# Mixer block with state-space scan, forgetting attention, spatial gating and projections

A Trainium2 kernel in raw Bass, and a series of changes to it. Each change is traced through the code, then its result is given.

The kernel streams weight tiles from DRAM in the order listed by `stream_order`, through three slots of `W`, and splits each one not tagged `"ada"` into a float32r high part (`WH`) and low part (`WL`). `project` and `seq_project` form each product on TensorE as three matmuls (high by high, high by low, low by high) into PSUM banks. Vector, scalar and pool work such as the state-space scan, the attention and the normalisation is written as Python generators in `beside`, which `pump` advances between weight chunks. `op` and `dma` return a ticket of a semaphore and a count, and later operations wait on the tickets passed to `op`, `quiet` or `dma`. SBUF addresses are fixed by hand with `at`, so buffers of different phases share bytes, and the tickets, with the order of each engine's queue, order their reuse.

## The inputs

The reference program's inputs, by name, type and shape:

~~~text
x: float32 [1, 512, 2048]
norm_g: float32 [1, 2048]
w_in: float32 [1, 2048, 14336]
conv_w: float32 [1, 3, 2048]
w_out_a: float32 [1, 2048, 2048]
a_re: float32 [1, 64, 64]
a_im: float32 [1, 64, 64]
log_dt: float32 [1, 64]
b_re: float32 [1, 64, 64, 16]
b_im: float32 [1, 64, 64, 16]
c_re: float32 [1, 64, 16, 64]
c_im: float32 [1, 64, 16, 64]
d_skip: float32 [1, 64, 16]
w_glu: float32 [1, 1024, 1024]
b_glu: float32 [1, 1024]
w_out_b: float32 [1, 1024, 2048]
w_o: float32 [1, 2048, 2048]
final_g: float32 [2048]
c_2: float32 [1, 2048]
norm_g_2: float32 [1, 2048]
w_ada_2: float32 [1, 2048, 6144]
b_ada_2: float32 [1, 6144]
w_in_2: float32 [1, 2048, 7184]
ln_v_g_2: float32 [1, 1024]
ln_v_b_2: float32 [1, 1024]
w_s_2: float32 [1, 8, 128, 128]
b_s_2: float32 [1, 8, 128]
b_f_2: float32 [1, 16]
w_out_2: float32 [1, 2048, 2048]
final_g_2: float32 [2048]
~~~

## The kernel

This version passes the check below. Parts that the changes do not touch are left out, as marked.

~~~python
from collections import deque
import numpy as np
import concourse.bass as bass
from concourse import mybir
F32 = mybir.dt.float32
F32R = mybir.dt.float32r
I32 = mybir.dt.int32
ALU = mybir.AluOpType
ACT = mybir.ActivationFunctionType
AX = mybir.AxisListType.X
S = 512
EPS = 1e-6
KB = 1024
BASE = 16512
MAGIC = 12582912.0
NW = 3
NB = 3
AHEAD = 2
PARAMS = [
    "xT", "w1", "wg", "wa", "wb", "wo", "w2", "wvv", "wf", "w3", "ada", "cols", "are", "aim", "ldt",
    "bstk", "cre", "cim", "wsT", "bsb",
]
COLS = [("g1", 16), ("fg", 16), ("g2", 16), ("fg2", 16), ("cw", 48), ("bglu", 8), ("dsk", 8),
        ("bada", 48), ("c2", 16), ("lng", 8), ("lnb", 8), ("bf", 1)]
class Flow:
    def __init__(self, engines, sems):
        self.engines = engines
        self.sems = sems
        self.count = {e: 0 for e in sems}
        self.seen = {e: {} for e in engines}
# ... lines 31 to 43 left out
    def op(self, eng, fn, *after):
        self._wait(eng, after)
        fn(self.engines[eng]).then_inc(self.sems[eng], 1)
        self.count[eng] += 1
        return self.sems[eng], self.count[eng]
    def quiet(self, eng, fn, *after):
        self._wait(eng, after)
        fn(self.engines[eng])
    def dma(self, slot, fn, *after):
        self._wait("sp", after)
        fn(self.engines["sp"]).then_inc(slot[0], 16)
        slot[1] += 16
        return slot[0], slot[1]
def stream_order(t):
    out = []
    def tiles(tag, w, m):
        for c in range(w.shape[1]):
            out.append((tag, w[m, c]))
    for m in range(8):
        tiles("u", t["w1"], 64 + m)
    for m in range(8):
        tiles("zb", t["w1"], 72 + m)
    for m in range(32):
        tiles("gate", t["w1"], 80 + m)
    n = 0
    for c in range(16):
        for part in (0, 2, 1, 3):
            for kc in range(2):
                out.append(("a", t["w1"][16 * part + c, kc]))
                if n % 20 < 16 and n < 120:
                    out.append(("ada", t["ada"][n // 20, n % 20]))
                n += 1
    for m in range(16):
# ... lines 77 to 99 left out
def program(nc, t, out):
    sem_names = ["pe", "act", "dve", "pool"]
    fl = Flow({"pe": nc.tensor, "act": nc.scalar, "dve": nc.vector, "pool": nc.gpsimd, "sp": nc.sync},
              {e: nc.alloc_semaphore("s_" + e) for e in sem_names})
    op, quiet = fl.op, fl.quiet
    def slot(name):
        return [nc.alloc_semaphore("d_" + name), 0]
    def at(name, kb, shape, dt=F32):
        return nc.alloc_sbuf_tensor_at(name, shape, dt, offset=BASE + int(kb * KB))
    bank = [nc.alloc_psum_tensor(f"bank{i}", [128, 512], F32) for i in range(8)]
    free = [[] for _ in range(8)]
    scratch = {n: nc.dram_tensor("scr_" + n, [k, 128, 512], F32, kind="Internal").ap()
               for n, k in (("zb", 8), ("ga", 16), ("gb", 16), ("x1", 16))}
    hH, hL = at("hH", 0, [128, 16, 512], F32R), at("hL", 32, [128, 16, 512], F32R)
    MA = at("MA", 0, [128, 16, 512])
# ... lines 115 to 117 left out
    QA = at("QA", 0, [65, 2, 2, 512])
    KA = at("KA", 8, [65, 2, 2, 512])
    PR = at("PR", 16, [128, 4, 512])
    PT = at("PT", 24, [128, 4, 512])
    WS = at("WS", 0, [128, 8, 128])
    BSB = at("BSB", 4, [128, 8, 128])
    CON = at("CON", 8, [128, 8, 128])
    SQ = at("SQ", 12, [128, 1024])
    MX = at("MX", 16, [128, 2, 512])
    YF = at("YF", 32, [128, 16, 512])
    X2 = at("X2", 0, [128, 16, 512])
    AH, AL = at("AH", 64, [128, 16, 512], F32R), at("AL", 96, [128, 16, 512], F32R)
    XS = at("XS", 96, [128, 16, 512])
    BH, BL = at("BH", 64, [128, 8, 512], F32R), at("BL", 80, [128, 8, 512], F32R)
    mH = at("mH", 96, [128, 16, 512], F32R)
    h2H, h2L = at("h2H", 64, [128, 16, 512], F32R), at("h2L", 96, [128, 16, 512], F32R)
    yH, yL = at("yH", 64, [128, 16, 512], F32R), at("yL", 96, [128, 16, 512], F32R)
    CB = at("CB", 64, [128, 2, 32, 32])
    CR = at("CR", 72, [128, 2, 32, 16])
    SM = at("SM", 76, [128, 32, 32])
    E0 = at("E0", 80, [128, 2, 32, 32])
    W0 = at("W0", 88, [128, 2, 32, 16])
    BRAW = at("BRAW", 92, [96, 2, 2, 128])
    BSTK = at("BSTK", 94, [96, 2, 2, 128], F32R)
    URAW = at("URAW", 96, [96, 2, 512])
    USTK = at("USTK", 100, [96, 2, 512], F32R)
    TAB = at("TAB", 104, [128, 2, 2, 512])
    V = at("V", 112, [128, 4, 512])
    HH = at("HH", 120, [128, 2, 2, 512])
    YK = at("YK", 64, [128, 16, 512])
    W = at("W", 128, [128, NW, 1024])
    WH, WL = at("WH", 140, [128, NB, 1024], F32R), at("WL", 152, [128, NB, 1024], F32R)
    U = at("U", 164, [128, 8, 512])
    VV = at("VV", 164, [128, 4, 1024])
    SO = at("SO", 180, [128, 2, 512])
    SI = at("SI", 184, [128, 2, 512])
    T = at("T", 188, [128, 4, 512])
    CV = at("CV", 196, [128, 514])
    ACC = at("ACC", 198.25, [128, 1024])
    RS = at("RS", 198.25, [128, 2, 512])
    ncol = sum(n for _, n in COLS)
    PC = at("PC", 202.25, [128, ncol])
    ONE = at("ONE", 203.25, [128, 128])
    IDT = at("IDT", 203.75, [128, 128])
    CAU = at("CAU", 204.25, [128, 128])
    MOD = at("MOD", 204.75, [128, 48])
    SC = at("SC", 205, [128, 16])
    ST = at("ST", 205.25, [128, 80])
    NF = at("NF", 205.75, [16, 512])
# ... lines 167 to 174 left out
    ada = {"n": 0, "acc": None, "free": None}
    def fetch(i):
        if i < len(order):
            src = order[i][1]
            landed[i] = fl.dma(wsl[i % NW], lambda e, i=i, src=src: e.dma_start(W[:, i % NW, :], src),
                               wfree.get(i - NW))
# ... lines 181 to 196 left out
            def reduce(cb=cb, m=m):
                for q in range(8):
                    mm = op("pe", lambda e: e.matmul(bank[3][:, q:q + 1], ACC[:, q * 128:(q + 1) * 128],
                                                     ONE[:, 0:1], start=True, stop=True), m, free[3])
                k0 = cb * 8
                free[3] = [op("dve", lambda e: e.tensor_tensor(MOD[:, k0:k0 + 8], bank[3][:, 0:8],
                                                               col["bada"][:, k0:k0 + 8], ALU.add), mm)]
                ada["free"] = free[3]
                ada["mod"] = free[3]
            ada["due"] = (state["use"] + 3, reduce)
    def prepare():
        i = state["next"]
        if i >= len(order):
            return False
        state["next"] += 1
        if order[i][0] == "ada":
            ada_chunk(i)
        else:
            n = state["split"]
            state["split"] += 1
            b = n % NB
            w, wh, wl = W[:, i % NW, :], WH[:, b, :], WL[:, b, :]
            mh = op("act", lambda e: e.activation(wh, w, ACT.Copy), landed[i], used.get(n - NB))
            who = "pool" if low_on["every"] and n % low_on["every"] == 0 else "dve"
            ml = op(who, lambda e: e.tensor_tensor(wl, w, wh.bitcast(F32), ALU.subtract),
                    mh, landed[i], used.get(n - NB))
            wfree[i] = [mh, ml]
            parts[n] = (b, [mh, ml])
        fetch(i + NW)
        return True
    def chunk():
        n = state["use"]
        state["use"] += 1
        if "due" in ada and ada["due"][0] <= n:
            ada.pop("due")[1]()
        while state["split"] <= n + AHEAD and prepare():
            pass
        return n, parts[n][0], parts[n][1]
    beside = deque()
    debt = [0.0]
    def pump(budget):
        debt[0] += budget
        while beside and debt[0] > 0:
            try:
                debt[0] -= next(beside[0])
            except StopIteration:
                beside.popleft()
        if not beside:
            debt[0] = 0.0
    def drain_beside():
        while beside:
            pump(1.0)
    BUDGET = {"v": 0.0}
    def project(b, nch, XH, XL, ready):
        for kc in range(nch):
            n, s, m = chunk()
            for k8 in range(8):
                k = 8 * kc + k8
                wh, wl = WH[:, s, 128 * k8:128 * k8 + 128], WL[:, s, 128 * k8:128 * k8 + 128]
                first, last = k == 0, k == 8 * nch - 1
                quiet("pe", lambda e, wh=wh, k=k, first=first: e.matmul(bank[b][:, :], wh, XH[:, k, :],
                                                                        start=first, stop=False),
                      m, ready[k], free[b] if first else None)
                quiet("pe", lambda e, wh=wh, k=k: e.matmul(bank[b][:, :], wh, XL[:, k, :],
                                                           start=False, stop=False))
                def lo(e, wl=wl, k=k, last=last):
                    return e.matmul(bank[b][:, :], wl, XH[:, k, :], start=False, stop=last)
                if k8 == 7:
                    mark = op("pe", lo)
                else:
                    quiet("pe", lo)
            used[n] = mark
            if kc < nch - 1:
                pump(BUDGET["v"])
        return mark
    ring = {"n": 0}
    def next_bank():
        ring["n"] += 1
        return ring["n"] % 3
    def split(H, L, src, after, war=None):
        mh = op("act", lambda e: e.activation(H, src, ACT.Copy), after, war)
        ml = op("dve", lambda e: e.tensor_tensor(L, src, H.bitcast(F32), ALU.subtract), mh, after, war)
        return [mh, ml]
    d_par = slot("par")
    pc = fl.dma(d_par, lambda e: e.dma_start(PC[:, :], t["cols"]))
    one = op("pool", lambda e: e.memset(ONE[:, :], 1.0))
    z1 = op("pool", lambda e: e.memset(IDT[:, :], 0.0))
    z2 = op("pool", lambda e: e.memset(CAU[:, :], 0.0))
    idt = op("pool", lambda e: e.affine_select(out=IDT[:, :], in_=IDT[:, :], compare_op=ALU.not_equal,
                                               fill=1.0, base=0, pattern=[[-1, 128]],
                                               channel_multiplier=1), z1)
    cau = op("pool", lambda e: e.affine_select(out=CAU[:, :], in_=CAU[:, :], compare_op=ALU.is_ge,
                                               fill=-1e30, base=0, pattern=[[-1, 128]],
                                               channel_multiplier=1), z2)
    dx = [slot(f"x{i}") for i in range(8)]
    xin = [fl.dma(dx[i], lambda e, i=i: e.dma_start(XS[:, 2 * i:2 * i + 2, :],
                                                    t["xT"][2 * i:2 * i + 2].rearrange("k p s -> p k s")))
           for i in range(8)]
    for i in range(NW):
        fetch(i)
    d_ssm = [slot(f"ssm{i}") for i in range(3)]
    def token_sums(x, b, *after):
        for q in range(4):
            mm = op("pe", lambda e: e.matmul(bank[b][:, q:q + 1], x[:, 128 * q:128 * q + 128], ONE[:, 0:1],
                                             start=True, stop=True), free[b], one, *after)
        return mm
    def inv_rms(i, b, mm, pre=None, times=None):
        r, v, y = R4(i), R4(4), R4(5)
        m = op("dve", lambda e: e.tensor_scalar(v, bank[b][:, 0:4], 1.0 / 2048, EPS if pre is None else 0.0,
                                                ALU.mult, ALU.add), mm)
        free[b] = [m]
        if pre is not None:
            m = op("dve", lambda e: e.tensor_tensor(v, v, pre, ALU.mult), m)
            m = op("dve", lambda e: e.tensor_tensor(v, v, pre, ALU.mult), m)
            m = op("dve", lambda e: e.tensor_scalar(v, v, EPS, None, ALU.add), m)
        m = op("act", lambda e: e.activation(y, v, ACT.Sqrt), m)
        m = op("dve", lambda e: e.reciprocal(r, y), m)
        m = op("dve", lambda e: e.tensor_tensor(y, r, r, ALU.mult), m)
        m = op("dve", lambda e: e.tensor_tensor(y, y, v, ALU.mult), m)
# ... lines 316 to 320 left out
    def spread(i, b, *after):
        for q in range(4):
            mm = op("pe", lambda e: e.matmul(bank[b][:, 128 * q:128 * q + 128],
                                             R4(i)[:, q:q + 1].to_broadcast([128, 128]), IDT[:, :],
                                             start=True, stop=True), free[b], idt, *after)
        return mm
    def R4(i):
        return ST[:, 56 + 4 * i:60 + 4 * i]
# ... lines 329 to 352 left out
    def dv(fn, *after):
        dve_last[0] = op("dve", fn, dve_last[0], *after)
        return dve_last[0]
    def ts(o, a, s1, s2, o0, o1=None, *after):
        if o1 is None:
            return dv(lambda e: e.tensor_scalar(o, a, s1, None, o0), *after)
        return dv(lambda e: e.tensor_scalar(o, a, s1, s2, o0, o1), *after)
    def tt(o, a, b, o0, *after):
        return dv(lambda e: e.tensor_tensor(o, a, b, o0), *after)
    def stt(o, a, s, b, o0, o1, *after):
        return dv(lambda e: e.scalar_tensor_tensor(out=o, in0=a, scalar=s, in1=b, op0=o0, op1=o1), *after)
# ... lines 364 to 379 left out
    def sm(i):
        return SM[:, i, :]
    SMI = at("SMI", 76 + 3.75, [128, 32], I32)
# ... lines 383 to 498 left out
    def ssm_tiles():
        mag = ssm["mag"]
        tabfree, hfree, tab, hm = [None] * 2, [None] * 2, {}, {}
        bufree = [None, None]
        bu, stk = {}, {}
        dstk, dstb = [slot(f"stk{i}") for i in range(2)], [slot(f"stb{i}") for i in range(2)]
        rawfree, stkfree = [None, None], [None, None]
        def table(j):
# ... lines 507 to 515 left out
            P = "pool"
            m = op(P, lambda e: e.tensor_tensor(c, er, wr, ALU.mult), ssm["turn"], tabfree[b])
            m2 = op(P, lambda e: e.tensor_tensor(x1_, ei, wi, ALU.mult), tab.get(j - 1))
            m = op(P, lambda e: e.tensor_tensor(c, c, x1_, ALU.subtract), m, m2)
            m3 = op(P, lambda e: e.tensor_tensor(s, er, wi, ALU.mult))
            m4 = op(P, lambda e: e.tensor_tensor(x2_, ei, wr, ALU.mult))
            tab[j] = op(P, lambda e: e.tensor_tensor(s, s, x2_, ALU.add), m3, m4)
        def stack(j):
            ut, i, s = j // 4, j % 4, j % 2
            for z in range(3):
                du = fl.dma(dstk[s], lambda e: e.dma_start(URAW[32 * z:32 * z + 32, s, :],
                                                           U[32 * i:32 * i + 32, ut, :]),
                            uready[ut], rawfree[s], xs_free)
            db = fl.dma(dstb[s], lambda e: e.dma_start(BRAW[:, s, :, :], t["bstk"][j]), rawfree[s], xs_free)
            mu = op("act", lambda e: e.activation(USTK[:, s, :], URAW[:, s, :], ACT.Copy), du, stkfree[s])
            mb = op("act", lambda e: e.activation(BSTK[:, s, :, :], BRAW[:, s, :, :], ACT.Copy), db, stkfree[s])
            ul, bl = USTK[0:32, s, :], BSTK[64:96, s, :, :]
            m1 = op("pool", lambda e: e.tensor_tensor(ul, URAW[0:32, s, :], ul.bitcast(F32), ALU.subtract), mu)
            m2 = op("dve", lambda e: e.tensor_tensor(bl, BRAW[64:96, s, :, :], bl.bitcast(F32), ALU.subtract), mb)
            rawfree[s] = [m1, m2]
            stk[j] = [m1, m2, mu, mb]
        def products(j):
            b = 4 + 2 * (j % 2)
            s = j % 2
            for z in range(2):
                bu[j] = op("pe", lambda e: e.matmul(bank[b + z][:, :], BSTK[:, s, z, :], USTK[:, s, :],
                                                    start=True, stop=True), stk[j], bufree[j % 2])
            stkfree[s] = bu[j]
        def readout(j):
            ut, i = j // 4, j % 4
            o = bank[3][32 * i:32 * i + 32, :]
            quiet("pe", lambda e: e.matmul(o, CB[:, 0, j, :], HH[:, j % 2, 0, :], start=True, stop=False),
                  hm[j], ssm["cb"], free[3])
            hfree[j % 2] = op("pe", lambda e: e.matmul(o, CB[:, 1, j, :], HH[:, j % 2, 1, :],
                                                       start=False, stop=True))
        def skip_term(ut):
            m = op("dve", lambda e: e.scalar_tensor_tensor(out=U[:, ut, :], in0=U[:, ut, :],
                                                           scalar=col["dsk"][:, ut:ut + 1], in1=bank[3][:, :],
                                                           op0=ALU.mult, op1=ALU.add), hfree[1])
            free[3] = [m]
            ssm["y"][ut] = m
# ... lines 557 to 561 left out
        for j in range(32):
# ... lines 563 to 572 left out
            yield 1.2
            c2 = op("dve", lambda e: e.tensor_tensor(v[2], c, bi, ALU.mult))
            d = op("dve", lambda e: e.tensor_tensor(v[3], s, br, ALU.mult))
            bufree[j % 2] = d
            yield 1.2
            a = op("dve", lambda e: e.tensor_tensor(v[0], v[0], v[1], ALU.add), a, b)
            b = op("dve", lambda e: e.tensor_tensor(v[2], v[2], v[3], ALU.subtract), c2, d)
            yield 1.2
            rb = mag[:, j:j + 1].to_broadcast([128, 512])
            a = op("dve", lambda e: e.tensor_tensor_scan(v[1], rb, v[0], 0.0, ALU.mult, ALU.add), a)
            yield 1.1
            b = op("dve", lambda e: e.tensor_tensor_scan(v[3], rb, v[2], 0.0, ALU.mult, ALU.add), b)
            yield 1.1
            if j >= 1 and j % 4 == 0:
                skip_term(j // 4 - 1)
                yield 0.6
            hr, hi = HH[:, j % 2, 0, :], HH[:, j % 2, 1, :]
            c2 = op("dve", lambda e: e.tensor_tensor(v[0], c, v[1], ALU.mult), a)
            d = op("dve", lambda e: e.tensor_tensor(v[2], s, v[3], ALU.mult), b)
            yield 1.2
            f = op("dve", lambda e: e.tensor_tensor(hr, v[0], v[2], ALU.subtract), c2, d, hfree[j % 2])
            f = op("dve", lambda e: e.tensor_tensor(v[0], s, v[1], ALU.mult), f)
            g = op("dve", lambda e: e.tensor_tensor(v[2], c, v[3], ALU.mult))
            tabfree[j % 2] = g
            yield 1.8
            hm[j] = op("dve", lambda e: e.tensor_tensor(hi, v[0], v[2], ALU.add), f, g)
            dve_last[0] = hm[j]
            yield 3.5
            debt[0] += 2.9
            readout(j)
        yield 3.0
        skip_term(7)
    BUDGET["v"] = 3.2
    beside.append(ssm_params())
    for m in range(8):
        b = next_bank()
        mk = project(b, 2, hH, hL, hready)
        uready[m] = op("act", lambda e, m=m, b=b: e.activation(U[:, m, :], bank[b][:, :], ACT.Copy), mk)
        free[b] = [uready[m]]
        pump(BUDGET["v"])
    drain_beside()
    beside.append(ssm_tiles())
    BUDGET["v"] = 4.1
    low_on["every"] = 3
# ... lines 617 to 619 left out
    def spill(func, b, mk, dst):
        i = so_n[0] % 2
        so_n[0] += 1
        m = op("act", lambda e: e.activation(SO[:, i, :], bank[b][:, :], func), mk, so_free[i], acc)
        free[b] = [m]
        so_free[i] = fl.dma(so[i], lambda e: e.dma_start(dst, SO[:, i, :]), m)
        return so_free[i]
    stored = {}
# ... lines 628 to 655 left out
        def w(i, c=c):
            return col["cw"][:, 16 * i + c:16 * i + c + 1]
# ... lines 658 to 676 left out
    def yb_parts():
        gl = []
        for i in range(8):
            gl.append(op("act", lambda e, i=i: e.activation(U[:, i, :], U[:, i, :], ACT.Gelu_apprx_tanh),
                         ssm["y"][i]))
        yield 4.0
        for i in range(8):
            ybready[i] = split(ybH[:, i, :], ybL[:, i, :], U[:, i, :], gl[i], mk_h)
            yield 1.2
# ... lines 686 to 690 left out
    def load(src, after=None):
        i = si_n[0] % 2
        si_n[0] += 1
        return i, SI[:, i, :], fl.dma(si[i], lambda e: e.dma_start(SI[:, i, :], src), after, si_free[i])
# ... lines 695 to 766 left out
    r1 = inv_rms(0, 3, m1)
    r2 = inv_rms(1, 4, m2, pre=R4(0), times=R4(0))
    free[5] = ssm_done
    sp2, sp1 = spread(1, 4, r2), spread(0, 5, r1)
    rc2 = op("act", lambda e: e.activation(RS[:, 1, :], bank[4][:, :], ACT.Copy), sp2)
    h2ready, tf = [], [None] * 4
    for k in range(16):
        o = T[:, k % 4, :]
        sh = MOD[:, k:k + 1]
        m = op("dve" if k % 2 == 0 else "pool",
               lambda e: e.tensor_tensor(o, YK[:, k, :], RS[:, 1, :], ALU.mult), rc2, yk[k], tf[k % 4], s1, s2)
        mh = op("act", lambda e: e.activation(h2H[:, k, :], o, ACT.Identity, bias=sh), m, mk_b)
        ml = op("dve", lambda e: e.scalar_tensor_tensor(out=h2L[:, k, :], in0=o, scalar=sh,
                                                        in1=h2H[:, k, :].bitcast(F32), op0=ALU.add,
                                                        op1=ALU.subtract), mh, m, mk_o)
        h2ready.append([mh, ml])
        tf[k % 4] = [mh, ml]
    h2_all = tf
# ... lines 785 to 787 left out
    def residual():
        rc1 = op("act", lambda e: e.activation(RS[:, 0, :], bank[5][:, :], ACT.Copy), sp1)
        free[5] = [rc1]
        for k in range(16):
            x = X1[:, k, :]
            m = op("dve", lambda e: e.scalar_tensor_tensor(out=x, in0=x, scalar=col["fg"][:, k:k + 1],
                                                           in1=RS[:, 0, :], op0=ALU.mult, op1=ALU.mult),
                   rc1, x1raw[k], q2, yk[k])
            x1out[k % 2] = fl.dma(dx1[k % 2], lambda e: e.dma_start(scratch["x1"][k], x), m, x1out[k % 2])
            yield 0.6
    WF = at("WF", 164, [128, 16, 16])
    WFH, WFL = at("WFH", 165, [128, 16, 16], F32R), at("WFL", 166, [128, 16, 16], F32R)
    dwf = slot("wf")
    wf = fl.dma(dwf, lambda e: e.dma_start(WF[:, :, :], t["wf"]), mk_g)
    wfp = split(WFH[:, :, :], WFL[:, :, :], WF[:, :, :], wf, mk_g)
    fps = bank[3][0:16, :]
    for k in range(16):
        f_, l_ = k == 0, k == 15
        quiet("pe", lambda e, k=k, f_=f_: e.matmul(fps, WFH[:, k, :], h2H[:, k, :],
                                                   start=f_, stop=False), wfp, h2ready[k], free[3])
        quiet("pe", lambda e, k=k: e.matmul(fps, WFH[:, k, :], h2L[:, k, :], start=False, stop=False))
        if l_:
            fm = op("pe", lambda e, k=k: e.matmul(fps, WFL[:, k, :], h2H[:, k, :], start=False, stop=True))
        else:
            quiet("pe", lambda e, k=k: e.matmul(fps, WFL[:, k, :], h2H[:, k, :], start=False, stop=False))
    EI = at("EI", 196, [16, 512], I32)
    nf = {}
    def forget():
        x, a, b_, c_ = (T[0:16, i, :] for i in range(4))
        n16, e16 = RS[0:16, 0, :], RS[0:16, 1, :]
        bf = col["bf"][0:16, 0:1]
        m = ts(x, fps, bf, None, ALU.add, None, fm, h2_all)
        free[3] = [m]
        stt(a, x, -1.0, x, ALU.mult, ALU.min)
        yield 1.0
        yield from exp_steps(b_, a, n16, c_, EI[:, :])
        yield 8.0
        ts(a, b_, 2.0, None, ALU.add)
        dv(lambda e: e.reciprocal(a, a))
        tt(a, a, b_, ALU.mult)
        tt(c_, a, a, ALU.mult)
        yield 3.0
        ts(b_, c_, 1.0 / 15, None, ALU.mult)
        for n in (13, 11, 9, 7, 5, 3):
            stt(b_, b_, 1.0 / n, c_, ALU.add, ALU.mult)
            yield 0.7
        stt(b_, b_, 1.0, a, ALU.add, ALU.mult)
        ts(x, x, 0.0, None, ALU.min)
        stt(x, b_, -2.0, x, ALU.mult, ALU.add)
        yield 2.0
        ts(x, x, -1.0, None, ALU.mult)
        ones = ONE[0:16, 0:1].to_broadcast([16, 512])
        nf["m"] = dv(lambda e: e.tensor_tensor_scan(NF[:, :], ones, x, 0.0, ALU.mult, ALU.add))
        yield 1.6
    def seq_project(half, dst, func, war):
        bs = [0, 1, 2, 7]
        for kc in range(8):
            n, s, m = chunk()
            for k2 in range(2):
                k = 2 * kc + k2
                wh, wl = WH[:, s, 512 * k2:512 * k2 + 512], WL[:, s, 512 * k2:512 * k2 + 512]
                for q in range(4):
                    b = bs[q]
                    o = slice(128 * q, 128 * q + 128)
                    quiet("pe", lambda e, b=b, o=o, k=k, wh=wh: e.matmul(bank[b][:, :], h2H[:, k, o], wh,
                                                                         start=k == 0, stop=False),
                          m, h2ready[k], free[b] if k == 0 else None)
                    quiet("pe", lambda e, b=b, o=o, k=k, wl=wl: e.matmul(bank[b][:, :], h2H[:, k, o], wl,
                                                                         start=False, stop=False))
                    mark = op("pe", lambda e, b=b, o=o, k=k, wh=wh: e.matmul(bank[b][:, :], h2L[:, k, o], wh,
                                                                             start=False, stop=k == 15))
                    if k == 15:
                        ev = op("act", lambda e, b=b, q=q: e.activation(
                            dst[:, q, 512 * half:512 * half + 512], bank[b][:, :], func), mark, war)
                        free[b] = [ev]
            used[n] = mark
            pump(BUDGET["v"])
        return ev
    free[6] = free[7] = ssm_done
    BUDGET["v"] = 3.0
    beside.append(residual())
    beside.append(forget())
    seq_project(0, VV, ACT.Copy, fm)
    vb = seq_project(1, VV, ACT.Copy, fm)
    drain_beside()
    dka = [slot(f"ka{i}") for i in range(2)]
    qa1 = op("pool", lambda e: e.memset(QA[64:65, :, :, :], 1.0), x1out)
    att_free = [None, None]
    prfree = [None]
    ptfree = [None]
    AB = [4, 5, 6, 7]
    yready = {}
    stat = {"n": 0}
    finished = set()
    def attend(j, ready, gate):
        buf = j % 2
        osum = None
        for hh in range(2):
# ... lines 886 to 889 left out
            for q in range(4):
                w = 128 * (q + 1)
                b = AB[q]
                mm = op("pe", lambda e, q=q, w=w, b=b: e.matmul(bank[b][:, 0:w], QA[p, buf, hh, 128 * q:128 * q + 128],
                                                                KA[p, buf, hh, 0:w], start=True, stop=True),
                        ready, free[b])
                den.append(mm)
            if hh == 1:
                att_free[buf] = mm
            probs = []
            for q in range(4):
# ... lines 901 to 951 left out
        yield 0.7
    gate_free = [None, None]
    BUDGET["v"] = 3.2
    for j in range(8):
        buf = j % 2
        b = next_bank()
        mk = project(b, 2, h2H, h2L, h2ready)
        while j >= 2 and j - 2 not in finished:
            pump(1.0)
        ms = []
        for hh in range(2):
            ms.append(op("act", lambda e, b=b, hh=hh: e.activation(QA[0:64, buf, hh, :], bank[b][64 * hh:64 * hh + 64, :],
                                                                   ACT.Copy, scale=0.125),
                         mk, att_free[buf], qa1, x1out))
        free[b] = [ms[-1]]
        pump(BUDGET["v"])
        b = next_bank()
        mk = project(b, 2, h2H, h2L, h2ready)
        for hh in range(2):
            ms.append(op("act", lambda e, b=b, hh=hh: e.activation(KA[0:64, buf, hh, :], bank[b][64 * hh:64 * hh + 64, :],
                                                                   ACT.Copy), mk, att_free[buf], x1out))
        free[b] = [ms[-1]]
        for hh in range(2):
            kd = fl.dma(dka[buf], lambda e, hh=hh, buf=buf, j=j: e.dma_start(KA[64:65, buf, hh, :],
                                                                             NF[2 * j + hh:2 * j + hh + 1, :]),
                        nf["m"], att_free[buf], x1out)
        pump(BUDGET["v"])
        b = next_bank()
        mk = project(b, 2, h2H, h2L, h2ready)
        g_ = SI[:, buf, :]
        gt = op("act", lambda e, b=b, g_=g_: e.activation(g_, bank[b][:, :], ACT.Silu), mk, gate_free[buf],
                si_free[buf])
        free[b] = [gt]
        pump(BUDGET["v"])
        beside.append(attend(j, [*ms, kd, qa1], (g_, gt)))
    SGU = {}
    sgfree = [None, None]
    gated = {}
    def gates(h):
        i = h % 2
        u_, g_ = T[:, i, :], T[:, 2 + i, :]
        b = next_bank()
        mk = project(b, 2, h2H, h2L, h2ready)
        mu_ = op("act", lambda e: e.activation(u_, bank[b][:, :], ACT.Gelu), mk, sgfree[i], nf["m"])
        free[b] = [mu_]
        pump(BUDGET["v"])
        b = next_bank()
        mk = project(b, 2, h2H, h2L, h2ready)
        mg_ = op("act", lambda e: e.activation(g_, bank[b][:, :], ACT.Silu), mk, sgfree[i])
        free[b] = [mg_]
        m = op("dve", lambda e: e.tensor_tensor(YF[:, h, :], u_, g_, ALU.mult), mu_, mg_)
        sgfree[i] = m
        gated[h] = m
        pump(BUDGET["v"])
        return mk
    for h in range(4):
        gates(h)
    drain_beside()
    att_done = [hm_last(fl), free[3]]
    si_free = [*gate_free]
    va1 = seq_project(0, VV, ACT.Gelu, att_done)
    def sgu_const():
        d = slot("ws")
        fl.dma(d, lambda e: e.dma_start(WS[:, :, :], t["wsT"]), att_done)
        ld = fl.dma(d, lambda e: e.dma_start(BSB[:, :, :], t["bsb"]), att_done)
        for h in range(8):
            SGU["w", h] = op("pool", lambda e, h=h: e.affine_select(
                out=WS[:, h, :], in_=WS[:, h, :], compare_op=ALU.is_ge, fill=0.0, base=0,
                pattern=[[1, 128]], channel_multiplier=-1), ld)
        yield 2.0
        for h in range(8):
            b = 4 + h // 4
            mm = op("pe", lambda e, h=h, b=b: e.matmul(bank[b][:, 128 * (h % 4):128 * (h % 4) + 128], ONE[:, :],
                                                       WS[:, h, :], start=h % 4 == 0, stop=h % 4 == 3,
                                                       skip_group_check=True), SGU["w", h], free[b])
            if h % 4 == 3:
                for g in range(h - 3, h + 1):
                    m = op("dve", lambda e, g=g, b=b: e.scalar_tensor_tensor(
                        out=CON[:, g, :], in0=bank[b][:, 128 * (g % 4):128 * (g % 4) + 128],
                        scalar=col["lnb"][:, g:g + 1], in1=BSB[:, g, :], op0=ALU.mult, op1=ALU.add), mm, ld,
                        att_done)
                    SGU["c", g] = m
                free[b] = [m]
                yield 2.0
    beside.append(sgu_const())
    va2 = seq_project(1, VV, ACT.Gelu, att_done)
    lnm = []
    def layer_norm():
        for q in range(4):
            x = VV[:, q, :]
            mu, va, rr, yy = (ST[:, 32 + 4 * q + i:33 + 4 * q + i] for i in range(4))
            m = op("dve", lambda e, x=x, mu=mu: e.tensor_reduce(mu, x, AX, ALU.add), va1, va2)
            m = op("dve", lambda e, mu=mu: e.tensor_scalar(mu, mu, 1.0 / 1024, None, ALU.mult), m)
            m = op("dve", lambda e, x=x, mu=mu: e.tensor_scalar(x, x, mu, None, ALU.subtract), m)
            s = op("act", lambda e, x=x, va=va: e.activation(SQ[:, :], x, ACT.Square, accum_out=va), m,
                   lnm[-1] if lnm else None, att_done)
            yield 2.0
            m = op("dve", lambda e, va=va: e.tensor_scalar(va, va, 1.0 / 1024, EPS, ALU.mult, ALU.add), s)
            m = op("act", lambda e, va=va, yy=yy: e.activation(yy, va, ACT.Sqrt), m)
            m = op("dve", lambda e, rr=rr, yy=yy: e.reciprocal(rr, yy), m)
            m = op("dve", lambda e, rr=rr, yy=yy: e.tensor_tensor(yy, rr, rr, ALU.mult), m)
            m = op("dve", lambda e, va=va, yy=yy: e.tensor_tensor(yy, yy, va, ALU.mult), m)
            m = op("dve", lambda e, yy=yy: e.tensor_scalar(yy, yy, -0.5, 1.5, ALU.mult, ALU.add), m)
            m = op("dve", lambda e, rr=rr, yy=yy: e.tensor_tensor(rr, rr, yy, ALU.mult), m)
            lnm.append(op("dve", lambda e, x=x, rr=rr: e.tensor_scalar(x, x, rr, None, ALU.mult), m))
            yield 2.0
    beside.append(layer_norm())
    mixed = {}
    mfree = [None, None]
    def mix():
        for h in range(8):
            b = 6 + h % 2
            for q in range(4):
                mm = op("pe", lambda e: e.matmul(
                    bank[b][:, 128 * q:128 * q + 128], VV[:, q, 128 * h:128 * h + 128], WS[:, h, :],
                    start=q == 0, stop=q == 3, skip_group_check=True), lnm, SGU["w", h], free[b])
            o = MX[:, h % 2, :]
            o3 = o.rearrange("p (n t) -> p n t", t=128)
# ... lines 1070 to 1075 left out
            yield 3.0
            debt[0] += 1.8
            if h >= 4:
                while h not in gated:
                    yield 5.0
            yready[h] = op("dve", lambda e: e.tensor_tensor(YF[:, h, :], YF[:, h, :], o, ALU.mult), m, gated[h])
            yield 0.6
    beside.append(mix())
    for h in range(4, 8):
        mk = gates(h)
# ... lines 1086 to 1120 left out
    for sem, value in finals:
        nc.sync.wait_ge(sem, value)
def hm_last(fl):
    return fl.sems["pe"], fl.count["pe"]
mm_last = hm_last
def lay_out(i):
    import numpy as _np
    f = _np.ascontiguousarray
    def chan(w):
        k, n = w.shape
        return f(w.reshape(k // 1024, 8, 128, n // 128, 128).transpose(3, 0, 2, 1, 4)).reshape(
            n // 128, k // 1024, 128, 1024)
    def col(v):
        return v.reshape(-1, 128).T
# ... lines 1135 to 1145 left out
    def b_rows(b):
        o = _np.zeros((8, 4, 2, 16, 2, 64), _np.float32)
        v = b[0].reshape(8, 4, 2, 64, 16)
        for g in range(2):
            o[:, :, g, :, g, :] = v[:, :, g].transpose(0, 1, 3, 2)
        return o.reshape(32, 32, 128)
    def c_rows(c):
        return f(c[0].reshape(32, 2, 16, 64).transpose(1, 3, 0, 2)).reshape(128, 32, 16)
    return {
# ... lines 1155 to 1161 left out
        "bstk": f(_np.tile(_np.stack([b_rows(i["b_re"]), b_rows(i["b_im"])], axis=2), (1, 3, 1, 1))),
# ... lines 1163 to 1166 left out
def kernel(**inputs):
# ... lines 1168 to 1173 left out
    t = {n: nc.dram_tensor("in_" + n, arrays[n].shape, _mybir.dt.float32, kind="ExternalInput").ap() for n in PARAMS}
    out = nc.dram_tensor("out_y", (16, 128, 512), _mybir.dt.float32, kind="ExternalOutput").ap()
# ... lines 1176 to 1180 left out
~~~

## The check

Each version is built for the chip and then run in the instruction-level simulator with its race detector on. The run must end, and the outputs must be finite and agree with the reference within bounds. A version can fail by a data race (a PSUM bank conflict among them), a semaphore race, a deadlock, NaN or inf, wrong values, a read of memory that it has not written, or a refusal by the build. The simulator fills memory that was never written with NaN and refuses most reads of bytes that still belong to an earlier tile.

## Change 1, to the kernel above

~~~diff
--- before.py
+++ after.py
@@ -238,7 +238,8 @@
         debt[0] += budget
         while beside and debt[0] > 0:
             try:
-                debt[0] -= next(beside[0])
+                cost = next(beside[0])
+                debt[0] -= cost
             except StopIteration:
                 beside.popleft()
         if not beside:
@@ -247,25 +248,26 @@
         while beside:
             pump(1.0)
     BUDGET = {"v": 0.0}
+    def products8(b, kc, nch, XH, XL, ready):
+        n, s, m = chunk()
+        for k8 in range(8):
+            k = 8 * kc + k8
+            wh, wl = WH[:, s, 128 * k8:128 * k8 + 128], WL[:, s, 128 * k8:128 * k8 + 128]
+            first, last = k == 0, k == 8 * nch - 1
+            quiet("pe", lambda e: e.matmul(bank[b][:, :], wh, XH[:, k, :], start=first, stop=False),
+                  m, ready[k], free[b] if first else None)
+            quiet("pe", lambda e: e.matmul(bank[b][:, :], wh, XL[:, k, :], start=False, stop=False))
+            def low(e):
+                return e.matmul(bank[b][:, :], wl, XH[:, k, :], start=False, stop=last)
+            if k8 == 7:
+                mark = op("pe", low)
+            else:
+                quiet("pe", low)
+        used[n] = mark
+        return mark
     def project(b, nch, XH, XL, ready):
         for kc in range(nch):
-            n, s, m = chunk()
-            for k8 in range(8):
-                k = 8 * kc + k8
-                wh, wl = WH[:, s, 128 * k8:128 * k8 + 128], WL[:, s, 128 * k8:128 * k8 + 128]
-                first, last = k == 0, k == 8 * nch - 1
-                quiet("pe", lambda e, wh=wh, k=k, first=first: e.matmul(bank[b][:, :], wh, XH[:, k, :],
-                                                                        start=first, stop=False),
-                      m, ready[k], free[b] if first else None)
-                quiet("pe", lambda e, wh=wh, k=k: e.matmul(bank[b][:, :], wh, XL[:, k, :],
-                                                           start=False, stop=False))
-                def lo(e, wl=wl, k=k, last=last):
-                    return e.matmul(bank[b][:, :], wl, XH[:, k, :], start=False, stop=last)
-                if k8 == 7:
-                    mark = op("pe", lo)
-                else:
-                    quiet("pe", lo)
-            used[n] = mark
+            mark = products8(b, kc, nch, XH, XL, ready)
             if kc < nch - 1:
                 pump(BUDGET["v"])
         return mark
~~~

The change moves the matmul body of project into products8, whose closures bind no defaults, and makes pump take the yielded cost before reading debt[0]. Two things are to be checked: whether each closure runs before k, wh, wl, first and last change, and whether every operation still finds its tickets recorded when a generator's own additions to debt[0] count.

`Flow.op` and `Flow.quiet` call `self._wait(eng, after)` and then `fn(self.engines[eng])` before they return. Each lambda in `products8` therefore runs inside the call that receives it, while k, wh, wl, first and last belong to the current k8; `low` is redefined on every trip and used at once. The 24 matmuls of a chunk keep their operands, the start flag at k = 0 and the stop flag at the last k. `mark` is bound at k8 == 7 and stored in `used[n]`.

In `debt[0] -= next(beside[0])` Python reads `debt[0]` before the generator runs, so an addition made inside is lost. With `cost` taken first, `debt[0] += 2.9` and `debt[0] += 1.8` count, and a `pump` call can run further.

The order of generators stays: `beside[0]` is popped only at `StopIteration`, so `mix` starts after `layer_norm` has filled `lnm`. `ssm_tiles` is appended after all eight `uready`, and `mix` yields while `h not in gated`. In the lines printed, tickets exist before use, each wait names an operation already emitted, and `project`, on banks 0 to 2 from `next_bank`, shares no bank with `ssm_tiles` (3 to 7) or `mix` (6 and 7).

Verdict: it passes the check.

Result: the version passed the check.

## Change 2, to the kernel above

~~~diff
--- before.py
+++ after.py
@@ -590,8 +590,8 @@
             c2 = op("dve", lambda e: e.tensor_tensor(v[0], c, v[1], ALU.mult), a)
             d = op("dve", lambda e: e.tensor_tensor(v[2], s, v[3], ALU.mult), b)
             yield 1.2
-            f = op("dve", lambda e: e.tensor_tensor(hr, v[0], v[2], ALU.subtract), c2, d, hfree[j % 2])
-            f = op("dve", lambda e: e.tensor_tensor(v[0], s, v[1], ALU.mult), f)
+            op("dve", lambda e: e.tensor_tensor(hr, v[0], v[2], ALU.subtract), c2, d, hfree[j % 2])
+            f = op("dve", lambda e: e.tensor_tensor(v[0], s, v[1], ALU.mult))
             g = op("dve", lambda e: e.tensor_tensor(v[2], c, v[3], ALU.mult))
             tabfree[j % 2] = g
             yield 1.8
@@ -978,9 +978,8 @@
         pump(BUDGET["v"])
         b = next_bank()
         mk = project(b, 2, h2H, h2L, h2ready)
-        g_ = SI[:, buf, :]
-        gt = op("act", lambda e, b=b, g_=g_: e.activation(g_, bank[b][:, :], ACT.Silu), mk, gate_free[buf],
-                si_free[buf])
+        g_ = T[:, buf, :]
+        gt = op("act", lambda e, b=b, g_=g_: e.activation(g_, bank[b][:, :], ACT.Silu), mk, gate_free[buf], nf["m"])
         free[b] = [gt]
         pump(BUDGET["v"])
         beside.append(attend(j, [*ms, kd, qa1], (g_, gt)))
@@ -992,7 +991,7 @@
         u_, g_ = T[:, i, :], T[:, 2 + i, :]
         b = next_bank()
         mk = project(b, 2, h2H, h2L, h2ready)
-        mu_ = op("act", lambda e: e.activation(u_, bank[b][:, :], ACT.Gelu), mk, sgfree[i], nf["m"])
+        mu_ = op("act", lambda e: e.activation(u_, bank[b][:, :], ACT.Gelu), mk, sgfree[i], gate_free)
         free[b] = [mu_]
         pump(BUDGET["v"])
         b = next_bank()
@@ -1008,7 +1007,6 @@
         gates(h)
     drain_beside()
     att_done = [hm_last(fl), free[3]]
-    si_free = [*gate_free]
     va1 = seq_project(0, VV, ACT.Gelu, att_done)
     def sgu_const():
         d = slot("ws")
~~~

The change drops the wait between the hr subtraction and the next product into v[0], moves the attention gate from SI to T[:, buf, :], and adjusts the related waits. Two things are to be checked: whether hr's operands are read before v[0] and v[2] are rewritten, and whether the gate_free that gates passes covers every attend still to read T.

The subtraction into `hr` reads `v[0]` and `v[2]` on dve, and its ticket is now thrown away. The next line, `f = op("dve", lambda e: e.tensor_tensor(v[0], s, v[1], ALU.mult))`, writes `v[0]` with no ticket at all. The waits made for the subtraction, on `c2`, `d` and `hfree[j % 2]`, are all older than it. The Trainium skill's VectorE page says that the drain between two Vector operations is no data-visibility fence and that an operation which is not held starts earlier. So at j = 0 already, the write into `v[0]` is unordered against the read for `hr`. `g` then overwrites `v[2]` in the same way.

The gates lie in `T[:, buf, :]`, and `gates(h)` overwrites `T[:, i, :]` behind `gate_free` as it stands at emission. `while j >= 2 and j - 2 not in finished: pump(1.0)` forces attends 0 to 5 only, and `drain_beside()` comes after `gates(3)`. The list need not cover attends 6 and 7, which is a second risk. The scan comes before the attention, so the race on `v[0]` is met first.

Verdict: it fails with a data race.

Result: the version failed with a data race.

~~~text
RaceCondition: Single-core race (core 0)
WRITE(V_87) without proper synchronization with prior op READ(V_87) which is DVE instruction #281, but this WRITE is only synchronized with DVE instructions through #280.
Prior Instruction I-1501 : DVE TensorTensor wait:S[s_dve]>=280 out=[dt.float32@HH_88_set:[[2048, 128], [1, 512]]] in=[dt.float32@V_87_set:[[2048, 128], [1, 512]], dt.float32@V_87_set+1024:[[2048, 128], [1, 512]]] op=AluOpType.subtract  update:S[s_dve]++1
Current Instruction I-1502 : DVE TensorTensor out=[dt.float32@V_87_set:[[2048, 128], [1, 512]]] in=[dt.float32@TAB_86_set+512:[[2048, 128], [1, 512]], dt.float32@V_87_set+512:[[2048, 128], [1, 512]]] op=AluOpType.mult  update:S[s_dve]++1
~~~

## Change 3, to the kernel above

~~~diff
--- before.py
+++ after.py
@@ -992,7 +992,7 @@
         u_, g_ = T[:, i, :], T[:, 2 + i, :]
         b = next_bank()
         mk = project(b, 2, h2H, h2L, h2ready)
-        mu_ = op("act", lambda e: e.activation(u_, bank[b][:, :], ACT.Gelu), mk, sgfree[i], nf["m"])
+        mu_ = op("act", lambda e: e.activation(u_, bank[b][:, :], ACT.Gelu), mk, sgfree[i], gate_free)
         free[b] = [mu_]
         pump(BUDGET["v"])
         b = next_bank()
@@ -1008,7 +1008,6 @@
         gates(h)
     drain_beside()
     att_done = [hm_last(fl), free[3]]
-    si_free = [*gate_free]
     va1 = seq_project(0, VV, ACT.Gelu, att_done)
     def sgu_const():
         d = slot("ws")
~~~

The change makes the Gelu write in gates wait on gate_free instead of nf["m"], and removes the assignment of gate_free to si_free after the attention is drained. Two things are to be checked: whether the write to T still comes after forget has finished with T, and whether later loads into SI come after the last attend reads of the gates there.

`forget` ends with `nf["m"]`, the scan that reads x in T. The transfer `kd` waits on `nf["m"]`, and the score matmuls of `attend(j, [*ms, kd, qa1], (g_, gt))` wait on `ready`, which holds `kd`. `while j >= 2 and j - 2 not in finished: pump(1.0)` has emitted `attend(0)` before `gates(0)` is reached. The Gelu write waits on `mk`, a matmul later in the PE stream, and matmuls start and complete in program order. `mk` therefore implies the score matmul, `kd` and `nf["m"]`, and the write into T follows `forget`.

Every transfer, `load` included, is issued by SP in `fl.dma`. `drain_beside()` emits the last attend before `seq_project(0, VV, ACT.Gelu, att_done)`. The two `seq_project` calls that follow take 16 chunks; each `prepare` stores `mh` on act and `ml` on dve or pool in `wfree[i]`, and `fetch(i + NW)` makes SP wait for them. These queues are strict FIFO, so SP passes only after the attend operations queued before them; `sgu_const` adds the PE count through `att_done`. Later loads into SI come after the gate reads.

Verdict: it passes the check.

Result: the version passed the check.
